# A change to a kernel

A Trainium2 kernel in Tile. Each change is traced through the code before it is run; then its result is given, and at the end why.

## The inputs

From the reference program:

~~~python
D_MODEL = 1024
BATCH = 1
SEQ = 2048
DEPTH = 1
DEC_BATCH = 8
DEC_SEQ = 8
PAST_LEN = 16384
PAGE_SIZE = 128
MIX_WIDTH = D_MODEL
SGU_WIDTH = MIX_WIDTH // 2
SGU_GROUPS = 8
SGU_GROUP_DIM = SGU_WIDTH // SGU_GROUPS
SGU_CHUNK = 128
RET_WIDTH = MIX_WIDTH - SGU_WIDTH
RET_HEADS = 4
RET_DK = RET_WIDTH // RET_HEADS
RET_DV = RET_WIDTH // RET_HEADS
RET_CHUNK = 128
ROPE_THETA = 10000.0
PLE_DIM = 256
RMS_EPS = 1e-6
LN_EPS = 1e-5
IN_WIDTH = 3 * SGU_WIDTH + RET_HEADS * (2 * RET_DK + 2 * RET_DV)
kernel_name = "hybrid_sgu_retention_decode_step"
_drawn_inputs = setup_inputs
def setup_inputs(seed: int = 0) -> dict:
    key = jax.random.key(seed)
    ks = jax.random.split(key, 16)
    f32 = jnp.float32
    nrm = lambda k, shape, s: jax.random.normal(k, shape, f32) * s
    return {
        "x_prompt": nrm(ks[0], (BATCH, SEQ, D_MODEL), 1.0),
        "x_sample": nrm(ks[1], (DEC_BATCH, DEC_SEQ, D_MODEL), 1.0),
        "state_ret": nrm(ks[2], (DEPTH, DEC_BATCH, RET_HEADS, RET_DK, RET_DV), 0.5),
        "p_prompt": nrm(ks[3], (DEPTH, BATCH, SEQ, PLE_DIM), 1.0),
        "p_sample": nrm(ks[4], (DEPTH, DEC_BATCH, DEC_SEQ, PLE_DIM), 1.0),
        "w_in": nrm(ks[5], (DEPTH, D_MODEL, IN_WIDTH), D_MODEL ** -0.5),
        "w_out": nrm(ks[6], (DEPTH, MIX_WIDTH, D_MODEL), MIX_WIDTH ** -0.5),
        "norm_pre": 1.0 + nrm(ks[7], (DEPTH, D_MODEL), 0.05),
        "norm_post": 1.0 + nrm(ks[8], (DEPTH, D_MODEL), 0.05),
        "sgu_w": nrm(ks[9], (DEPTH, SGU_GROUPS, SGU_CHUNK, SGU_CHUNK), SGU_CHUNK ** -0.5),
        "sgu_b": 1.0 + nrm(ks[10], (DEPTH, SGU_GROUPS, SGU_CHUNK), 0.1),
        "sgu_ln": 1.0 + nrm(ks[11], (DEPTH, SGU_WIDTH), 0.05),
        "ret_gn": 1.0 + nrm(ks[12], (DEPTH, RET_HEADS * RET_DV), 0.05),
        "w_ple_proj": nrm(ks[13], (DEPTH, PLE_DIM, D_MODEL), PLE_DIM ** -0.5),
        "w_ple_gate": nrm(ks[14], (DEPTH, D_MODEL, D_MODEL), D_MODEL ** -0.5),
    }
def setup_inputs(seed=0):
    import zlib
    import numpy as np
    out = dict(_drawn_inputs(seed))
    spreads = {}
    factors = {}
    for name, (base, spread) in spreads.items():
        noise = np.random.default_rng([zlib.crc32(name.encode()), seed]).standard_normal(out[name].shape)
        drawn = base * np.exp(spread * noise) if base else spread * noise
        out[name] = __import__('jax').numpy.asarray(drawn.astype(out[name].dtype))
    for name, factor in factors.items():
        out[name] = (out[name] * factor).astype(out[name].dtype)
    return out
~~~

## The kernel

This version passes the check below. Parts that the changes do not touch are left out, as marked.

~~~python
import heapq
import math
from contextlib import ExitStack
import numpy as np
import concourse.bacc as bacc
import concourse.bass as bass
import concourse.tile as tile
from concourse import bass_utils, mybir
from concourse._compat import with_exitstack
F32 = mybir.dt.float32
F32R = mybir.dt.float32r
BF16 = mybir.dt.bfloat16
AF = mybir.ActivationFunctionType
ALU = mybir.AluOpType
ENG = mybir.EngineType
P = 128
D = 1024
KD = 8
NT = 16
TS = 64
SB = 8
SL = 8
PAST = 16384
HEADS = 4
DK = 128
G = 8
RMS_EPS = 1e-6
LN_EPS = 1e-5
GELU_C = math.sqrt(2.0 / math.pi)
GELU_A = 0.044715
SAMPLE = NT
GAMMA = [1.0 - 2.0 ** (-5.0 - h) for h in range(HEADS)]
PH_T = 104
PH_S = 114
PH_U = 74
PH_O = 138
LAG_L = 14
LAG_O = 30
LAG_D = 12
LAG_W = 14
WARM = 36
F_A = 7
F_B = 20
F_0 = 10
F_U = 22
SLOTS = 101
class Stream:
    def __init__(self):
        self.count = 0
        self.live = []
        self.seq = 0
        self.events = []
    def at(self, count, fn):
        self.seq += 1
        heapq.heappush(self.events, (count, self.seq, fn))
    def later(self, lag, fn):
        self.at(self.count + lag, fn)
    def start(self, gen, lag=0):
        self.seq += 1
        item = [self.count + lag, self.seq, gen]
        self.live.append(item)
        return item
    def _step(self, item):
        try:
            lag = next(item[2])
            item[0] = self.count + (lag or 0)
        except StopIteration:
            self.live.remove(item)
    def _due(self):
        while self.events and self.events[0][0] <= self.count:
            heapq.heappop(self.events)[2]()
    def tick(self):
        self.count += 1
        self._due()
        for item in sorted((i for i in self.live if i[0] <= self.count), key=lambda i: (i[0], i[1])):
            self.pe = False
            self._step(item)
            if self.pe:
                break
    def finish(self, item):
        while item in self.live:
            self._step(item)
    def drain(self):
        while self.live or self.events:
            self.tick()
@with_exitstack
def hybrid_step(ctx: ExitStack, tc: tile.TileContext, a: dict):
    nc = tc.nc
    V, S, GP, PE, SY = nc.vector, nc.scalar, nc.gpsimd, nc.tensor, nc.sync
    const = ctx.enter_context(tc.tile_pool(name="const", bufs=1))
    ring = ctx.enter_context(tc.tile_pool(name="ring", bufs=SLOTS))
    work = ctx.enter_context(tc.tile_pool(name="work", bufs=2))
    ps_main = ctx.enter_context(tc.tile_pool(name="ps_main", bufs=4, space=bass.MemoryType.PSUM))
    ps_side = ctx.enter_context(tc.tile_pool(name="ps_side", bufs=4, space=bass.MemoryType.PSUM))
    dram = ctx.enter_context(tc.tile_pool(name="dram", bufs=1, space=bass.MemoryType.DRAM))
    uid = [0]
    def name(s):
        uid[0] += 1
        return f"{s}_{uid[0]}"
    def slot(label, shape, dt=F32):
        return ring.tile(shape, dt, tag="slot", name=name(label))
    def wtile(shape, dt=F32):
        return slot("W", shape, dt)
    def xhalves(shape, dt=F32, label="X"):
        return [slot(label, shape, dt) for _ in range(2)]
    def t2k(shape, dt=F32):
        return slot("t2", shape, dt)
    def t1k(shape, dt=F32):
        return slot("t1", shape, dt)
    def block_rows(n):
        return work.tile([P, D], F32, tag="bt", name=name("bt"), bufs=2)[0:n]
    def tiny(w):
        return work.tile([P, w], F32, tag="tiny", name=name("ti"), bufs=16)
    def zbank():
        return ps_main.tile([P, 512], F32, tag="z", name=name("z"))
    def sbank():
        return ps_side.tile([P, 512], F32, tag="s", name=name("s"))
    f = lambda ap: ap.bitcast(F32)
    specs = dict(npre=[P, KD], mask=[P, HEADS, P], tril=[P, P], cols=[P, 16], sbias=[P, G], retgn=[P, 4], sbias_s=[TS, G], mask_s=[TS, TS], maskb=[P, SB])
    cst = {k: const.tile(s, F32, name="c_" + k) for k, s in specs.items()}
    npre, mask, tril, cols, sbias, retgn, sbias_s, mask_s, maskb = (cst[k] for k in specs)
    wk = {False: cols[:, 0:4], True: cols[0:TS, 4:8]}
    epsd = {False: cols[:, 8:12], True: cols[0:TS, 12:16]}
    rsall = const.tile([P, NT + 1, 6], F32, name="rsall")
    factors = const.tile([P, 3], F32, name="factors")
    for i, v in enumerate((0.5, math.sqrt(GELU_A), GELU_C)):
        GP.memset(factors[:, i : i + 1], v)
    nhalf = const.tile([P, 2], F32, name="nhalf")
    GP.memset(nhalf, -0.5)
    zero = const.tile([P, P], BF16, name="zero")
    GP.memset(zero, 0.0)
    warm = const.tile([P, 1], F32, name="warm")
    S.activation(out=warm, in_=nhalf[:, 0:1], func=AF.Tanh)
    mixT = [dram.tile([4 if t < NT else 2, P, KD, 32], F32, name=f"mixT{t}") for t in range(NT + 1)]
    x2T = [dram.tile([4 if t < NT else 2, P, KD, 32], F32, name=f"x2T{t}") for t in range(NT + 1)]
    xsum = [
        {k: [dram.tile([P, 4, P], F32, name=f"x{k}{j}{i}") for i in "hl"] for k in ("S1", "S2", "S3", "S4")} for j in range(NT // 2)
    ]
    x2d = [dram.tile([P if t < NT else TS, D], F32, name=f"x2d{t}") for t in range(NT + 1)]
    st = Stream()
    np_ = lambda t: TS if t == SAMPLE else P
    def store(dst, src, q=None):
        st.later(LAG_D, lambda: (q or SY).dma_start(out=dst, in_=src))
    def blocks(tile_, src, n):
        parts = src if isinstance(src, list) else [src]
        out = tile_.rearrange("p (b k r) -> p b k r", b=4, r=32)
        by_k, k = out.rearrange("p b k r -> p k b r"), 0
        for part in parts:
            nk = part.shape[1] // P
            V.transpose(out=by_k[:, k : k + nk], in_=part.rearrange("p (k b r) -> p k b r", b=4, r=32))
            k += nk
        return out
    def scatter(dst, src, n, qu=None):
        def go(q):
            (qu or SY).dma_start(
                out=dst[q].rearrange("(b c) k r -> c b k r", b=4), in_=src[32 * q : 32 * q + 32]
            )
        for q in range(n // 32):
            st.later(LAG_D + 3 * q, lambda q=q: go(q))
    def mm(out, l, r, start, stop, again=False):
        st.pe = True
        PE.matmul(out, lhsT=l, rhs=r, start=start, stop=stop, skip_group_check=again)
    def weight_pass(specs):
        table, steps = {}, []
        for spec in specs:
            cell = []
            def load(spec=spec, cell=cell):
                raw = wtile([P, 512])
                SY.dma_start(out=raw, in_=spec[2])
                cell.append(raw)
            def high(spec=spec, cell=cell):
                raw, sc = cell[0], spec[3]
                hi = wtile([P, 512], F32R)
                if sc is None:
                    S.copy(out=hi, in_=raw)
                else:
                    S.activation(out=hi, in_=raw, func=AF.Copy, scale=sc)
                cell.append(hi)
            def low(spec=spec, cell=cell):
                (raw, hi), sc = cell, spec[3]
                lo = wtile([P, 512], F32R)
                if sc is None:
                    V.tensor_tensor(out=lo, in0=raw, in1=f(hi), op=ALU.subtract)
                else:
                    V.scalar_tensor_tensor(out=lo, in0=raw, scalar=sc, in1=f(hi), op0=ALU.mult, op1=ALU.subtract)
                table[spec[0], spec[1]] = (hi, lo)
                cell.clear()
            steps.append((load, high, low))
        return table, steps
    def fill(steps, counts):
        for (load, high, low), c in zip(steps, counts):
            st.at(c - LAG_W, load)
            st.at(c, high)
            st.at(c + 3, low)
    def in_specs(groups):
        return [(g, k, a["w_in"][g, k], npre[:, k : k + 1]) for g in groups for k in range(KD)]
# ... lines 197 to 212 left out
    def load_xT(t):
        src = a["xsT"] if t == SAMPLE else a["xT"][t]
        raw = xhalves([P, 4, np_(t)])
        for h in range(2):
            SY.dma_start(out=raw[h], in_=src[:, 4 * h : 4 * h + 4, :])
        return raw
    def load_tok(t):
        src = a["xs"] if t == SAMPLE else a["x"][t]
        raw = xhalves([P, 512])
        for h in range(2):
            SY.dma_start(out=raw[h][0 : np_(t)], in_=src[:, 512 * h : 512 * h + 512])
        return raw
    def main_mms(t, ops, table, g, ks, bank):
# ... lines 226 to 228 left out
        for i, k in enumerate(ks):
            first, last = i == 0, i == n - 1
            if t == SAMPLE:
                out.append(lambda k=k, first=first: mm(bank[0], op(0, k), table[g, k][0], first, False))
                out.append(lambda k=k, last=last: mm(bank[0], op(0, k), table[g, k][1], False, last))
            else:
                out.append(lambda k=k, first=first: mm(bank[0], op(0, k), table[g, k][0], first, False))
                out.append(lambda k=k: mm(bank[0], op(0, k), table[g, k][1], False, False))
                out.append(lambda k=k, last=last: mm(bank[0], op(1, k), table[g, k][0], False, last))
        return out
    def result_of(t, bank):
        yield 1
        if t != SAMPLE:
            return bank
        c = t2k([TS, 512])
        S.copy(out=c, in_=bank[TS:P, :])
        yield 3
        V.tensor_tensor(out=c, in0=bank[0:TS, :], in1=c, op=ALU.add)
        yield 3
        return c
    def rms_scale(out, ssq, n, scale):
        GP.tensor_scalar(out=out, in0=ssq, scalar1=scale, scalar2=RMS_EPS, op0=ALU.mult, op1=ALU.add)
        GP.tensor_tensor(out=out, in0=out, in1=nhalf[0:n, 0:1], op=ALU.pow)
    sgu = {}
    def sgu_weights():
        raw = xhalves([P, 4, P])
        for h in range(2):
            SY.dma_start(out=raw[h], in_=a["sguT"][:, 4 * h : 4 * h + 4, :])
        yield 20
        his, los = xhalves([P, 4, P], F32R), xhalves([P, 4, P], F32R)
        for h in range(2):
            V.tensor_tensor(out=raw[h], in0=raw[h], in1=tril.unsqueeze(1).broadcast_to([P, 4, P]), op=ALU.mult)
            yield 3
            S.copy(out=his[h], in_=raw[h])
            yield 3
            V.tensor_tensor(out=los[h], in0=raw[h], in1=f(his[h]), op=ALU.subtract)
        sgu["w"] = (his, los)
    def sgu_norm():
        lnw = work.tile([P, 512], F32, tag="lc", name="lnw", bufs=1)
        SY.dma_start(out=lnw, in_=a["sgu_ln"])
        sgu["ln"] = lnw
    def sgu_weights_sample():
        raw = t2k([TS, G, TS])
        SY.dma_start(out=raw, in_=a["sguT_s"])
        yield 16
        V.tensor_tensor(out=raw, in0=raw, in1=mask_s.unsqueeze(1).broadcast_to([TS, G, TS]), op=ALU.mult)
        sgu["ws"] = raw
    def gelu(src, t):
        n = np_(t)
        g = t2k([P, 512])[0:n]
        S.activation(out=g, in_=src, func=AF.Square, scale=rsall[0:n, t, 4:5])
        yield 4
        V.scalar_tensor_tensor(out=g, in0=g, scalar=1.0, in1=src, op0=ALU.add, op1=ALU.mult)
        yield 4
        S.activation(out=g, in_=g, func=AF.Tanh, scale=rsall[0:n, t, 5:6])
        yield 4
        V.scalar_tensor_tensor(out=g, in0=g, scalar=1.0, in1=src, op0=ALU.add, op1=ALU.mult)
        return g
    sbatch = {}
    su_ = {}
    def s_post(t, part, bank):
        n = np_(t)
        src = yield from result_of(t, bank)
        rsh, s2 = rsall[0:n, t, 3:4], rsall[0:n, t, 2:3]
        b = t // 4
        if part == 0:
# ... lines 295 to 300 left out
            fc = tiny(1)[0:n]
            GP.tensor_tensor(out=fc, in0=mv[:, 1:2], in1=rsall[0:n, t, 1:2], op=ALU.add)
            GP.tensor_tensor(out=fc, in0=fc, in1=nhalf[0:n, 0:1], op=ALU.pow)
            yield 6
            V.tensor_scalar(out=w, in0=w, scalar1=mv[:, 0:1], scalar2=fc, op0=ALU.subtract, op1=ALU.mult)
            yield 2
            GP.tensor_tensor(out=w, in0=w, in1=sgu["ln"][0:n], op=ALU.mult)
            yield 7
            if t == SAMPLE:
                store(a["o_sguv"], w)
                sbatch["v", b] = w
            else:
# ... lines 313 to 317 left out
                for q in range(4):
# ... lines 319 to 321 left out
                    yield 1
                    GP.tensor_tensor(out=los[q][:, :, t % 4, :], in0=i, in1=f(o), op=ALU.subtract)
        elif part == 1:
            su_[t] = yield from gelu(src, t)
        else:
            th = t2k([P, 512])[0:n]
            S.activation(out=th, in_=src, func=AF.Tanh, scale=rsh)
            yield 4
            V.scalar_tensor_tensor(out=th, in0=th, scalar=1.0, in1=src, op0=ALU.add, op1=ALU.mult)
# ... lines 331 to 373 left out
        for h in range(2):
            yield 2
            for i in range(2):
                bt = blocks(t2k([P, 512]), [us[h][c][:, i, :] for c in range(2)], P)
                scatter(mixT[4 * b + 2 * h + i][:, :, 0:4, :], bt, P)
                yield 3
    def sgu_sample(uu):
        v = sbatch.pop(("v", SAMPLE // 4))
        ps = sbank()
        for g in range(G):
            c = slice(64 * g, 64 * g + 64)
            mm(ps[0:TS, c], sgu["ws"][:, g, :], v[:, c], True, True)
            yield 0
        yield 1
        for g in range(G):
            c = slice(64 * g, 64 * g + 64)
            V.scalar_tensor_tensor(
                out=uu[:, c], in0=ps[0:TS, c], scalar=sbias_s[:, g : g + 1], in1=uu[:, c], op0=ALU.add, op1=ALU.mult
            )
        scatter(mixT[SAMPLE][:, :, 0:4, :], blocks(t2k([TS, 512]), uu, TS), TS)
    def rms_of_x(t, tok):
        n = np_(t)
        acc2 = tiny(2)[0:n]
        for h in range(2):
            S.activation(out=tok[h][0:n], in_=tok[h][0:n], func=AF.Square, accum_out=acc2[:, h : h + 1])
        yield 6
        r = rsall[0:n, t, 0:1]
        acc = tiny(1)[0:n]
        GP.tensor_tensor(out=acc, in0=acc2[:, 0:1], in1=acc2[:, 1:2], op=ALU.add)
        GP.tensor_scalar(out=acc, in0=acc, scalar1=1.0 / D, scalar2=RMS_EPS, op0=ALU.mult, op1=ALU.add)
        GP.tensor_tensor(out=r, in0=acc, in1=nhalf[0:n, 0:1], op=ALU.pow)
        GP.tensor_tensor(out=rsall[0:n, t, 3:6], in0=factors[0:n], in1=r.broadcast_to([n, 3]), op=ALU.mult)
        GP.tensor_scalar(out=rsall[0:n, t, 1:2], in0=acc, scalar1=4.0 * LN_EPS, scalar2=None, op0=ALU.mult)
        GP.tensor_tensor(out=rsall[0:n, t, 2:3], in0=rsall[0:n, t, 3:4], in1=rsall[0:n, t, 3:4], op=ALU.mult)
    ret = {}
    def r_qk(t, pr, bank, done=False):
        base = st.count - 24
        n = np_(t)
        smp = t == SAMPLE
        src = (bank if done else (yield from result_of(t, bank)))[0:n]
        rs = rsall[0:n, t, 0:1]
        cs = ret.pop(("cs", t))
        v8 = src.rearrange("p (x c) -> p x c", c=64)
        t1, t2 = t2k([P, 4, 2, 64])[0:n], t2k([P, 4, 2, 64])[0:n]
        cosb = cs[0:n, 0:64].unsqueeze(1).broadcast_to([n, 8, 64])
        sinb = cs[0:n, 64:128].unsqueeze(1).broadcast_to([n, 8, 64])
        V.scalar_tensor_tensor(out=t1.rearrange("p x y c -> p (x y) c"), in0=v8, scalar=rs, in1=cosb, op0=ALU.mult, op1=ALU.mult)
        V.scalar_tensor_tensor(out=t2.rearrange("p x y c -> p (x y) c"), in0=v8, scalar=rs, in1=sinb, op0=ALU.mult, op1=ALU.mult)
        yield 6
        qk = t2k([P, 4, 2, 64])[0:n]
        GP.tensor_tensor(out=qk[:, :, 0, :], in0=t1[:, :, 0, :], in1=t2[:, :, 1, :], op=ALU.subtract)
        GP.tensor_tensor(out=qk[:, :, 1, :], in0=t1[:, :, 1, :], in1=t2[:, :, 0, :], op=ALU.add)
        qk = qk.rearrange("p x y c -> p x (y c)")
        w = wk[smp][:, 2 * pr : 2 * pr + 2].unsqueeze(2).broadcast_to([n, 2, P])
        GP.tensor_tensor(out=qk[:, 2:4, :], in0=qk[:, 2:4, :], in1=w, op=ALU.mult)
        ret["k", t] = qk
        ret["at", t] = st.count
        yield 10
        bt = blocks(t2k([P, 512])[0:n], qk.rearrange("p x c -> p (x c)"), n)
        qkT = dram.tile([n // 32, P, 4, 32], F32, tag=f"qkT{n}", name=name("qkT"), bufs=4)
        scatter(qkT, bt, n)
        yield max(0, base + PH_T - LAG_L - st.count)
        raw = t2k([P, n // 32, 4, 32])
        SY.dma_start(out=raw, in_=qkT.rearrange("a p k r -> p a k r"))
        yield LAG_L
        T = t2k([P, 4, n])
        S.copy(out=T.rearrange("p k (a r) -> p a k r", r=32), in_=raw)
        ret["T", t] = (T, st.count + 3)
    def r_vg(t, pr, bank, done=False):
        n = np_(t)
        base = st.count - 48
        src = (bank if done else (yield from result_of(t, bank)))[0:n]
        rs, rsh = rsall[0:n, t, 0:1], rsall[0:n, t, 3:4]
        v = t1k([P, 2, P])[0:n]
        S.activation(out=v.rearrange("p h e -> p (h e)"), in_=src[:, 0:256], func=AF.Copy, scale=rs)
        g = t1k([P, 256])[0:n]
        S.activation(out=g, in_=src[:, 256:512], func=AF.Tanh, scale=rsh)
        yield 4
        V.scalar_tensor_tensor(out=g, in0=g, scalar=1.0, in1=src[:, 256:512], op0=ALU.add, op1=ALU.mult)
        yield max(0, base + PH_U - st.count)
        while ("k", t) not in ret or st.count < ret["at", t] + F_U:
            yield 2
        yield from (r_sample if t == SAMPLE else r_tile)(t, pr, v, g)
    def r_scores(t, msk):
        n = np_(t)
        while ("T", t) not in ret or st.count < ret["T", t][1]:
            yield 2
        T = ret["T", t][0]
        ret["scored"] = st.count
        ps = sbank()[0:n, 0 : 2 * n].rearrange("p (h c) -> p h c", h=2)
        for h in range(2):
            mm(ps[:, h, :], T[:, 2 + h, :], T[:, h, :], True, True)
            yield 0
        yield 1
        s = t1k([P, 2, n])[0:n]
        V.tensor_tensor(out=s, in0=ps, in1=msk, op=ALU.mult)
        ret["S", t] = s
    def r_norm(t, pr, ps, g):
        n = np_(t)
        smp = t == SAMPLE
        yield 1
        stt = tiny(12).rearrange("p (h s) -> p h s", h=2)[0:n]
        mv = tiny(4).rearrange("p (h s) -> p h s", h=2)[0:n]
        for h in range(2):
            V.bn_stats(out=stt[:, h, :], in_=ps[:, h, :])
        for h in range(2):
            V.bn_aggr(out=mv[:, h, :], in_=stt[:, h, :])
        yield 3
        hs = slice(2 * pr, 2 * pr + 2)
        fc = tiny(2)[0:n]
        GP.tensor_tensor(out=fc, in0=mv[:, :, 1], in1=epsd[smp][:, hs], op=ALU.add)
        GP.tensor_tensor(out=fc, in0=fc, in1=nhalf[0:n], op=ALU.pow)
        GP.tensor_scalar(out=fc, in0=fc, scalar1=rsall[0:n, t, 3:4], scalar2=None, op0=ALU.mult)
        yield 6
        o = t1k([P, 2, P])[0:n]
# ... lines 489 to 493 left out
        yield 3
        GP.tensor_tensor(out=o, in0=o, in1=g.rearrange("p (h e) -> p h e", h=2), op=ALU.mult)
        yield 4
        bt = blocks(t1k([P, 256])[0:n], o.rearrange("p h e -> p (h e)"), n)
        scatter(mixT[t][:, :, 4 + 2 * pr : 6 + 2 * pr, :], bt, n)
    def r_tile(t, pr, v, g):
        while ret.get(("turn", pr), 0) != t:
            yield 2
        base = st.count - PH_U
        qk = ret.pop(("k", t))
        pu = sbank()[:, 0:256].rearrange("p (h e) -> p h e", h=2)
        for h in range(2):
            mm(pu[:, h, :], qk[:, 2 + h, :], v[:, h, :], True, True)
            yield 0
        yield 1
# ... lines 509 to 513 left out
        else:
            for h in range(2):
# ... lines 516 to 518 left out
                )
        if t == NT - 1:
            yield 2
            for h in range(2):
                S.mul(out=new[:, h, :], in_=new[:, h, :], mul=GAMMA[2 * pr + h] ** -P)
            store(a["o_stp"][:, 2 * pr : 2 * pr + 2, :], new)
        else:
            ret["st"] = new
        yield max(0, base + PH_S - st.count)
        yield from r_scores(t, mask[:, 2 * pr : 2 * pr + 2, :])
        T = ret.pop(("T", t))[0]
        yield max(0, max(base + PH_O, ret["scored"] + 22) - st.count)
        s = ret.pop(("S", t))
        po = sbank()[:, 0:256].rearrange("p (h e) -> p h e", h=2)
# ... lines 533 to 539 left out
    def r_sample_state(pr):
        ret["maskq"] = wtile([P, SB, TS])
        SY.dma_start(out=ret["maskq"], in_=a["maskq"])
        for h in range(2):
            sts, split = [], []
            for q in range(2):
                s = wtile([P, 4, P])
                SY.dma_start(out=s, in_=a["state"][2 * pr + h, q])
                yield 20
                S.mul(out=s, in_=s, mul=GAMMA[2 * pr + h] ** SL)
                sts.append(s)
                for j in range(2):
                    c = wtile([P, 2, 2, P], F32R)
                    i = s[:, 2 * j : 2 * j + 2, :]
                    S.copy(out=c[:, :, 0, :], in_=i)
                    yield 3
                    V.tensor_tensor(out=c[:, :, 1, :], in0=i, in1=f(c[:, :, 0, :]), op=ALU.subtract)
                    split.append(c)
            yield 4
            ret["sst", h] = (sts, split)
    def masked_queries(qs):
        out = []
        for q in range(2):
            z = wtile([P, 4, 2, TS], F32R)
            for i in range(2):
                GP.tensor_tensor(
                    out=z[:, :, i, :],
                    in0=f(qs[:, i, :]).unsqueeze(1).broadcast_to([P, 4, TS]),
                    in1=ret["maskq"][:, 4 * q : 4 * q + 4, :],
                    op=ALU.mult,
# ... lines 570 to 573 left out
    def r_sample(t, pr, v, g):
        yield max(0, ret["sample", pr] - st.count)
        yield from r_scores(t, mask_s.unsqueeze(1).broadcast_to([TS, 2, TS]))
        T, qk = ret.pop(("T", t))[0], ret.pop(("k", t))
        zs = []
        for h in range(2):
# ... lines 580 to 598 left out
        S.copy(out=o, in_=po[TS:P])
# ... lines 600 to 603 left out
        kc, vc = wtile([P, 2, P], F32R), wtile([P, 4, P], F32R)
        k = qk[:, 2:4, :]
        S.copy(out=kc[0:TS], in_=k)
        S.copy(out=vc[0:TS, 0:2, :], in_=v)
        S.copy(out=vc[TS:P, 0:2, :], in_=v)
# ... lines 609 to 612 left out
        def by_batch(n, i, q):
            z = wtile([P, 4, P], F32R)[0:n]
            GP.tensor_tensor(
                out=z,
                in0=f(vc[0:n, i, :]).unsqueeze(1).broadcast_to([n, 4, P]),
                in1=maskb[0:n, 4 * q : 4 * q + 4].unsqueeze(2).broadcast_to([n, 4, P]),
                op=ALU.mult,
            )
            return z.rearrange("p b e -> p (b e)")
# ... lines 622 to 640 left out
    PRODUCTS = {
# ... lines 642 to 644 left out
    ORDER = ("m1", "m5", "u2", "c12", "u3", "c21", "c11")
    RETENTION = ("m1", "m5", "c11", "u2", "c12", "c21", "u3")
    def fast_weights(src, scale=None):
        table, raws, jobs = {}, {}, []
        def load(r, c, k):
            raw = slot("wraw", [P, 512])
            SY.dma_start(out=raw, in_=src(c, 4 * r + k))
            raws[r, c, k] = raw
        def scaled(r, c, k):
            sc = scale and scale(4 * r + k)
            if sc is not None:
                S.mul(out=raws[r, c, k], in_=raws[r, c, k], mul=sc)
        def job(key, k, raw, needs=(), total=None):
            cell = []
            def high():
                hi = slot("W", [P, 512], F32R)
                S.copy(out=hi, in_=raw())
                cell.append(hi)
            def low():
                lo = slot("W", [P, 512], F32R)
                V.tensor_tensor(out=lo, in0=raw(), in1=f(cell[0]), op=ALU.subtract)
                table[key, k] = (cell[0], lo)
                cell.clear()
            jobs.append(([lambda n=n: load(*n) for n in needs], [lambda n=n: scaled(*n) for n in needs], total, high, low))
        def combine(dst, x, y, op):
            V.tensor_tensor(out=raws[dst], in0=raws[x], in1=raws[y], op=op)
# ... lines 671 to 689 left out
    def fast_fill(jobs, counts):
        for (loads, scales, total, high, low), c in zip(jobs, counts):
            for fn in loads:
                st.at(c - 8 - LAG_W, fn)
            for fn in scales:
                st.at(c - 9, fn)
            if total:
                st.at(c - 7, total)
            st.at(c, high)
            st.at(c + 4, low)
    class Fast:
        first = False
        order = ORDER
        def __init__(self, tiles, tab, source, post, begin, aside, more):
            self.tiles, self.tab, self.source, self.post_, self.begin_ = tiles, tab, source, post, begin
            self.aside, self.more = aside, more
            self.sample = tiles[0] == SAMPLE
            self.raw, self.ops = {}, {}
            self.length = (32 if self.sample else 84) + sum(len(c) for c in aside)
        def load(self):
            for i, h in ((0, 0), (0, 1)) if self.sample else ((0, 0), (1, 0), (1, 1), (0, 1)):
                t = self.tiles[i]
                raw = slot("X", [P, np_(t) // 32, 4, 32])
                SY.dma_start(out=raw, in_=self.source[t].rearrange("a p k r -> p a k r")[:, :, 4 * h : 4 * h + 4, :])
                self.raw[i, h] = raw
        def split(self, key, raw):
            if self.sample:
                cat = slot("A", [P, 4, P], F32R)
                hi, lo, ops = cat[:, :, 0:TS], cat[:, :, TS:P], (cat,)
            else:
                hi, lo = ops = slot("A", [P, 4, P], F32R), slot("A", [P, 4, P], F32R)
            if raw.shape[1] != 4 or len(raw.shape) == 4:
                hi, lo = (o.rearrange("p k (a r) -> p a k r", r=32) for o in (hi, lo))
            S.copy(out=hi, in_=raw)
            yield 4
            V.tensor_tensor(out=lo, in0=raw, in1=f(hi), op=ALU.subtract)
            self.ops[key] = ops
        def total(self, x, y, op):
            out = slot("sum", [P, 4, 4, 32])
            V.tensor_tensor(out=out, in0=x, in1=y, op=op)
            return out
# ... lines 731 to 755 left out
        def begin(self):
            if self.begin_:
                self.begin_(self.tiles)
        def need(self, key):
            while key not in self.ops:
                assert self.prepping in st.live
                st._step(self.prepping)
        def main(self):
            return self.main_sample() if self.sample else self.main_pair()
# ... lines 765 to 772 left out
                        def go(x=x, y=y, b=b, k=k, j=j, new=new):
                            self.need(x)
                            start, stop = k == 0 and j == 0, k == 3 and j == 2
                            if start and new:
                                banks[b] = zbank() if b in "ac" else sbank()
                            hi, lo = self.ops[x]
                            wh, wl = self.tab[y, k]
                            mm(banks[b], (hi, hi, lo)[j][:, k, :], (wh, wl, wh)[j], start and new, stop, not new)
# ... lines 781 to 785 left out
        def after(self, p, banks):
            t0, t1 = self.tiles
            c = self.parts = getattr(self, "parts", {})
            yield 1
            def copy(key, b):
                c[key] = slot("C", [P, 512])
                S.copy(out=c[key], in_=banks[b])
            def add(key, b, t, part):
                V.tensor_tensor(out=c[key], in0=banks[b], in1=c[key], op=ALU.add)
                st.start(self.post_(t, part, c[key]), 1)
# ... lines 796 to 836 left out
                        def go(i=i, x=x, y=y, b=b, k=k, j=j):
                            self.need(x)
                            first, last = i < 2 and k == 0 and j == 0, k == 3 and j == 1
                            if first:
                                banks[b] = zbank()
                            mm(banks[b], self.ops[x][0][:, k, :], self.tab[y, k][j], first, last, i >= 2)
# ... lines 843 to 847 left out
    def spill_sums(j):
# ... lines 849 to 857 left out
        ]
        for key, raw, total in todo:
            total()
            yield 8
# ... lines 862 to 865 left out
            yield 10
            for o, d in zip((hi, lo), xsum[j][key]):
                store(d, f(o))
            yield 14
    class FastR(Fast):
        def __init__(self, tiles, tab, pr, order):
            self.pr, self.order = pr, order
            Fast.__init__(self, tiles, tab, None, self.finished, None, [], None)
        def finished(self, t, part, src):
            return (r_vg, r_qk)[part](t, self.pr, src, True)
        def load(self):
            for t in self.tiles:
                cs = work.tile([P, P], F32, tag="cs", name=name("cs"), bufs=5)
                SY.dma_start(out=cs[0 : np_(t)], in_=a["cs"][t, 0 : np_(t)])
                ret["cs", t] = cs
        def prep(self):
# ... lines 882 to 891 left out
            def fetch(x):
                if x in half:
                    i, h = half[x]
                    raws[x] = slot("X", [P, 4, P])
                    SY.dma_start(out=raws[x], in_=a["xT"][self.tiles[i]][:, 4 * h : 4 * h + 4, :])
                else:
                    ops = slot("A", [P, 4, P], F32R), slot("A", [P, 4, P], F32R)
                    for o, d in zip(ops, xsum[self.tiles[0] // 2][x]):
                        SY.dma_start(out=f(o), in_=d)
                    self.ops[x] = ops
            fetch(keys[0])
# ... lines 903 to 915 left out
    def c1_post(t, part, bank):
        src = (yield from result_of(t, bank))[0 : np_(t)]
# ... lines 918 to 922 left out
        junk = t2k([P, 512])[0:n]
        S.activation(out=junk, in_=src, func=AF.Square, accum_out=acc[:, part : part + 1])
        if part == 0:
            return
        yield 5
        r = tiny(1)[0:n]
        GP.tensor_tensor(out=r, in0=acc[:, 0:1], in1=acc[:, 1:2], op=ALU.add)
        rms_scale(r, r, n, 1.0 / D)
        yield 6
# ... lines 932 to 944 left out
    def c2_begin(tiles):
        def load():
            for t in tiles:
                for g in (1, 0):
                    tl = slot("x2", [P, 512])[0 : np_(t)]
                    SY.dma_start(out=tl, in_=x2d[t][:, 512 * g : 512 * g + 512])
                    c2["x2", t, g] = tl
        st.later(40 if 15 in tiles else 68, load)
    def c2_operands(tiles):
        raws = []
        for t in tiles:
            raw = t1k([P, 2, P])[:, :, 0 : np_(t)]
            SY.dma_start(out=raw, in_=(a["psT"] if t == SAMPLE else a["pT"][t]))
            raws.append(raw)
        yield 14
# ... lines 960 to 970 left out
    def c2_post(t, g, src):
        th = src[0 : np_(t)]
        S.activation(out=th, in_=th, func=AF.Tanh, scale=0.5)
        c2["th", t, g] = th
        yield 1
# ... lines 976 to 992 left out
                def go(k=k, j=j):
                    ops = c2["p", t]
                    if k == j == 0:
                        bank[0] = sbank()
                    wh, wl = tabP[g, k]
                    l, r, n = ((ops[0], (wh, wl)[j], 2) if t == SAMPLE else ((ops[0], ops[0], ops[1])[j], (wh, wl, wh)[j], 3))
                    mm(bank[0], l[:, k, :], r, k == j == 0, k == 1 and j == n - 1)
# ... lines 1000 to 1002 left out
    class Unit:
        def __init__(self, kind, tiles, tables, pr=None):
            self.kind, self.tiles, self.tab, self.pr = kind, tiles, tables, pr
            self.raw, self.ops = {}, {}
            self.first = False
            full = tiles[0] != SAMPLE
            self.length = {"S": 72 if full else 48, "R": 48 if full else 32, "C": 48 if full else 32}[kind] * len(tiles)
        def load(self):
            for t in self.tiles:
                if self.kind == "C":
                    self.raw[t] = xhalves([P, np_(t) // 32, 4, 32])
                    for h in range(2):
                        src = mixT[t].rearrange("a p k r -> p a k r")[:, :, 4 * h : 4 * h + 4, :]
                        SY.dma_start(out=self.raw[t][h], in_=src)
                    continue
                self.raw[t] = load_xT(t)
                if self.kind == "R":
                    cs = work.tile([P, P], F32, tag="cs", name=name("cs"), bufs=5)
                    SY.dma_start(out=cs[0 : np_(t)], in_=a["cs"][t, 0 : np_(t)])
                    ret["cs", t] = cs
                else:
                    self.raw["tok", t] = load_tok(t)
        def prep(self):
            for t in self.tiles:
                self.ops[t] = yield from split_cols(self.raw.pop(t), t, GP if self.kind == "S" else V)
                if self.kind == "S":
                    yield 2
                    yield from rms_of_x(t, self.raw["tok", t])
                    if t == SAMPLE:
                        st.start(sgu_weights_sample())
        def begin(self):
            if self.kind == "C":
                t = self.tiles[0]
                def load():
                    c1["tok", t] = load_tok(t)
                st.later(20, load)
        def main(self):
            kind, seq = self.kind, []
            def group(t, ops, g, ks, post, new_bank=zbank):
                bank = [None]
                mms = main_mms(t, ops, self.tab, g, ks, bank)
                first = mms[0]
                def begin():
                    bank[0] = new_bank()
                    first()
                out = [(c, None) for c in [begin] + mms[1:]]
                out[-1] = (out[-1][0], lambda: st.start(post(bank[0])))
                return out
            opsof = lambda key: _Lazy(self.ops, key)
            if kind == "S":
                for part in range(3):
# ... lines 1054 to 1058 left out
                    if len(per) == 1:
                        seq += per[0]
                    else:
                        for k in range(KD):
                            for p in per:
                                seq += p[3 * k : 3 * k + 3]
            elif kind == "C":
                t = self.tiles[0]
                for g in range(2):
                    seq += group(t, opsof(t), g, range(KD), lambda b, g=g: c1_post(t, g, b))
            else:
                t, pr = self.tiles[0], self.pr
                seq += group(t, opsof(t), 3 + 2 * pr, range(KD), lambda b: r_qk(t, pr, b))
                seq += group(t, opsof(t), 4 + 2 * pr, range(KD), lambda b: r_vg(t, pr, b))
            return seq
    class _Lazy:
        def __init__(self, d, k):
            self.d, self.k = d, k
        def __getitem__(self, i):
            return self.d[self.k] if i == 0 else None
    order = list(range(8)) + [SAMPLE] + list(range(8, NT))
    pairs = [[2 * j, 2 * j + 1] for j in range(NT // 2)]
    tabS, fillS = weight_pass(in_specs([1, 0, 2]))
    class Remap:
        def __getitem__(self, gk):
            return tabS[[1, 0, 2][gk[0]], gk[1]]
    tabR0, stepsR0 = weight_pass(in_specs([3, 4]))
    tabR1, jobsR1 = fast_weights(lambda c, k: a["w_in"][6 - c, k], lambda k: npre[:, k : k + 1])
    tabC1, stepsC1 = weight_pass([(g, k, a["w_out"][g, k], retgn[:, k - 4 : k - 3] if k > 3 else None) for g in range(2) for k in range(KD)])
    tabC2, jobsC2 = fast_weights(lambda c, k: a["w_gate"][c, k])
    tabP, stepsP = weight_pass([(g, k, a["w_ple"][g, k], None) for g in range(2) for k in range(2)])
    unitsS = [Unit("S", [0, 1, 2], Remap())] + [Unit("S", [t], Remap()) for t in order[3:]]
    unitsS[0].first = True
    unitsR0 = [Unit("R", [t], tabR0, 0) for t in [0, 1, 2, SAMPLE] + list(range(3, NT))]
    unitsR1 = [FastR(p, tabR1, 1, RETENTION if j else ORDER) for j, p in enumerate(pairs)] + [FastR([SAMPLE], tabR1, 1, ORDER)]
    unitsC1 = [Unit("C", [t], tabC1) for t in list(range(9)) + [SAMPLE] + list(range(9, NT))]
    unitsC2, before = [], []
    for j, tiles in enumerate(pairs[:4] + [[SAMPLE]] + pairs[4:]):
        aside = [ple_products(*tg) for tg in before]
        if tiles[0] == SAMPLE:
            before = [(SAMPLE, 1), (SAMPLE, 0)]
        else:
            t0, t1 = tiles
            before = [(t0, 1), (t1, 1), (t1, 0), (t0, 0)]
        if j == 8:
            own = [ple_products(*tg) for tg in before]
            aside = (aside + [[]] * 4)[0:4] + [own[0], own[1] + own[2] + own[3]]
        unitsC2.append(Fast(tiles, tabC2, x2T, c2_post, c2_begin, aside, c2_operands))
    units = unitsS + unitsR0 + unitsR1 + unitsC1 + unitsC2
    begin, c = {}, 0
    for u in units:
        begin[u] = c
        c += u.length
    with tc.manual_schedule(engines={ENG.PE, ENG.SP, ENG.Activation, ENG.DVE, ENG.Pool}):
        idle = sbank()
        for _ in range(WARM):
            PE.matmul(idle[:, 0:P], lhsT=zero, rhs=zero, start=True, stop=True)
        u0 = units[0]
        for t in u0.tiles:
            u0.ops[t] = [(slot("A", [P, 4, P], F32R), slot("A", [P, 4, P], F32R)) for _ in range(2)]
        def x_part(t, q):
            s = slice(2 * q, 2 * q + 2)
            raw = t1k([P, 2, P])
            SY.dma_start(out=raw, in_=a["xT"][t, :, s, :])
            hi, lo = u0.ops[t][q // 2]
            s = slice(2 * (q % 2), 2 * (q % 2) + 2)
            S.copy(out=hi[:, s, :], in_=raw)
            GP.tensor_tensor(out=lo[:, s, :], in0=raw, in1=f(hi[:, s, :]), op=ALU.subtract)
        for q in range(4):
            for j in range(2):
                load, high, low = fillS[2 * q + j]
                x_part(u0.tiles[j], q)
                load()
                if q == j == 0:
                    SY.dma_start(out=npre, in_=a["npre"])
                high()
                low()
            x_part(u0.tiles[2], q)
        def first_rms(t):
            tok = load_tok(t)
            st.start(rms_of_x(t, tok), 10)
        for j in range(16):
            st.at(F_A * j + F_0, fillS[8 + j][0])
            st.at(F_A * j + F_B + F_0, fillS[8 + j][1])
            st.at(F_A * j + F_B + F_0 + 3, fillS[8 + j][2])
        for j in range(3):
            st.at(24 + 14 * j, lambda j=j: first_rms(j))
        st.at(66, sgu_norm)
        for j, key in enumerate(list(specs)[1:]):
            st.at(90 + 5 * j, lambda key=key: SY.dma_start(out=cst[key], in_=a[key]))
        st.start(sgu_weights(), 150)
        first8 = lambda u2: [begin[u2] + 12 * j for j in range(8)]
        fill(stepsR0, [begin[unitsS[-1]] + 8 + 4 * j for j in range(8)] + [begin[unitsS[-1]] + 40 + 5 * j for j in range(8)])
        for j in range(NT // 2):
            st.start(spill_sums(j), 350 + 190 * j)
        last = begin[unitsR0[-1]]
        fast_fill(jobsR1, [last - 22 * (17 - j) for j in range(17)] + [last + 8 + 9 * j for j in range(11)])
        last = begin[unitsR1[-2]]
        fill(stepsC1, [last - 80 + 20 * j for j in range(6)] + [last + 44 + 8 * j for j in range(10)])
        for pr, u in ((0, unitsR0[3]), (1, unitsC1[1])):
            ret["sample", pr] = begin[u] + (PH_U if pr == 0 else 0)
            st.start(r_sample_state(pr), begin[u] - 96)
        last = begin[unitsC1[-1]]
        fast_fill(jobsC2, [last - 20 * (21 - j) for j in range(21)] + [last + 8 + 10 * j for j in range(7)])
        fill(stepsP, [last + 90 + 10 * j for j in range(4)])
        def c1_norm():
            ret["npost"] = xhalves([P, 512], label="npost")
            for h in range(2):
                SY.dma_start(out=ret["npost"][h], in_=a["npost"][:, 512 * h : 512 * h + 512])
        st.at(begin[unitsC1[0]] - 20, c1_norm)
        def start_prep(u):
            u.prepping = st.start(u.prep())
        for i, u in enumerate(units):
            if i == 0:
                continue
            if isinstance(u, FastR):
                lead = 48, 46
            elif isinstance(u, Fast):
                lead = 92, 54
            elif i == 1:
                lead = begin[u] - 118, begin[u] - 136
            elif i == 2:
                lead = begin[u] - 202, begin[u] - begin[units[1]]
            else:
                lead = begin[u] - begin[units[i - 2]], begin[u] - begin[units[i - 1]]
            st.at(begin[u] - lead[0], u.load)
            st.at(begin[u] - lead[1], lambda u=u: start_prep(u))
        for i, u in enumerate(units):
            assert st.count == begin[u]
            if isinstance(u, Unit) and i:
                st.finish(u.prepping)
            u.begin()
            for c, hook in u.main():
# ... lines 1192 to 1196 left out
def host_layout(x_prompt, x_sample, state_ret, p_prompt, p_sample, w_in, w_out, norm_pre, norm_post,
                sgu_w, sgu_b, sgu_ln, ret_gn, w_ple_proj, w_ple_gate):
    c = np.ascontiguousarray
    A = lambda v: np.asarray(v)
    x = A(x_prompt)[0].reshape(NT, P, D)
    xs = A(x_sample).reshape(TS, D)
    arr = {}
    arr["x"] = c(x)
    arr["xs"] = c(xs)
    arr["xT"] = c(x.reshape(NT, P, KD, P).transpose(0, 3, 2, 1))
    arr["xsT"] = c(xs.reshape(TS, KD, P).transpose(2, 1, 0))
    w = A(w_in)[0]
    groups = [w[:, 0:512], w[:, 512:1024], w[:, 1024:1536]]
    for pr in range(2):
# ... lines 1211 to 1217 left out
    rep = lambda v: c(np.tile(A(v)[0][None], (P, 1)))
# ... lines 1219 to 1222 left out
    arr["sguT_s"] = c(np.tile(sw[:, :SL, :SL].transpose(2, 0, 1), (SB, 1, SB)))
    sb = A(sgu_b)[0]
    arr["sbias"] = c(sb.T)
    arr["sbias_s"] = c(np.tile(sb[:, :SL].T, (SB, 1)))
    s0 = A(state_ret)[0]
    arr["state"] = c(s0.reshape(2, 4, HEADS, DK, DK).transpose(2, 0, 3, 1, 4))
    arr["pT"] = c(A(p_prompt)[0, 0].reshape(NT, P, 2, P).transpose(0, 3, 2, 1))
    arr["psT"] = c(A(p_sample)[0].reshape(TS, 2, P).transpose(2, 1, 0))
    return arr
def constants():
    arr = {}
    ex = -np.arange(64, dtype=np.float32) / np.float32(64)
    inv = (10000.0 ** ex.astype(np.float64)).astype(np.float32)
    cs = np.zeros((NT + 1, P, P), np.float32)
    for t in range(NT + 1):
        pos = np.arange(P) + P * t if t < NT else PAST + np.arange(P) % SL
        ang = (pos.astype(np.float32)[:, None] * inv[None]).astype(np.float64)
        cs[t, :, 0:64], cs[t, :, 64:128] = np.cos(ang), np.sin(ang)
# ... lines 1241 to 1249 left out
    arr["maskb"] = (j[:, None] % TS // SL == np.arange(SB)[None]).astype(np.float32)
    arr["maskq"] = np.ascontiguousarray(np.broadcast_to(arr["maskb"].T[None, :, 0:TS], (P, SB, TS)))
    cols = np.zeros((P, 16), np.float64)
    for o, (idx, cl, more) in enumerate(((j, P, P), (j % SL, SL, 0))):
        cols[:, 4 * o : 4 * o + 4] = gam[None] ** (more + cl - 1.0 - idx[:, None]) * DK ** -0.5
        cols[:, 8 + 4 * o : 12 + 4 * o] = LN_EPS / gam[None] ** (2.0 * (idx[:, None] - cl + 1.0))
    arr["cols"] = cols.astype(np.float32)
    return arr
OUTS = {
    "o_y": (NT, P, D),
    "o_ys": (TS, D),
    "o_stp": (DK, HEADS, DK),
# ... lines 1262 to 1264 left out
def kernel(**inputs):
# ... lines 1266 to 1269 left out
    for k, v in arrays.items():
        aps[k] = nc.dram_tensor(k, v.shape, mybir.dt.from_np(v.dtype), kind="ExternalInput").ap()
    for k, shp in OUTS.items():
        aps[k] = nc.dram_tensor(k, shp, F32, kind="ExternalOutput").ap()
    with tile.TileContext(nc) as tc:
        hybrid_step(tc, aps)
    if not nc.is_finalized():
        nc.finalize()
    res = bass_utils.run_bass_kernel_spmd(nc, [arrays], core_ids=[0])
    out = res.results[0]
    y = np.asarray(out["o_y"]).reshape(1, NT * P, D)
    ys = np.asarray(out["o_ys"]).reshape(SB, SL, D)
    stp = np.ascontiguousarray(np.asarray(out["o_stp"]).transpose(1, 0, 2))[None, None]
# ... lines 1283 to 1286 left out
~~~

## The check

Each version is built for the chip and then run in the instruction-level simulator with its race detector on. The run must end, and the outputs must be finite and agree with the reference within bounds. A version can fail by a data race, a semaphore race, a deadlock, NaN or inf, wrong values, a read of memory that it has not written, or a refusal by the build. The simulator fills memory that was never written with NaN and refuses most reads of bytes that still belong to an earlier tile. Tile gives a tile its slot at its first write; tiles of one tag take their slots in the order in which the code first writes them, while other ready work may be reordered; a deadlock over slots is found when the kernel is built. The race detector takes semaphore waits and drains, with what follows from them, as order. Queue order serves between TensorE's matmuls and transposes, except in the row-tile case below; on another engine it does not order a compute instruction's write after an earlier compute instruction's read, whatever the distance. It also counts as data races, when nothing orders them, two engines on one PSUM bank and 32-partition quadrant, reads included; two matmuls from different row tiles of one tiling mode into one bank and quadrant; and two Pool instructions in which different Q7 cores both read or both write the same 16 partitions, the cores being counted from each operand's start partition. A wait on an engine's compute instruction covers its earlier compute instructions. Most reads of SBUF or PSUM bytes last written under another tensor's name are refused, padding included.

## Change 1, to the kernel above

~~~diff
--- before.py
+++ after.py
@@ -30,10 +30,10 @@
 GELU_A = 0.044715
 SAMPLE = NT
 GAMMA = [1.0 - 2.0 ** (-5.0 - h) for h in range(HEADS)]
-PH_T = 104
-PH_S = 114
+PH_T = 108
+PH_S = 122
 PH_U = 74
-PH_O = 138
+PH_O = 146
 LAG_L = 14
 LAG_O = 30
 LAG_D = 12
@@ -121,7 +121,7 @@
     npre, mask, tril, cols, sbias, retgn, sbias_s, mask_s, maskb = (cst[k] for k in specs)
     wk = {False: cols[:, 0:4], True: cols[0:TS, 4:8]}
     epsd = {False: cols[:, 8:12], True: cols[0:TS, 12:16]}
-    rsall = const.tile([P, NT + 1, 6], F32, name="rsall")
+    rsall = const.tile([P, NT + 1, 10], F32, name="rsall")
     factors = const.tile([P, 3], F32, name="factors")
     for i, v in enumerate((0.5, math.sqrt(GELU_A), GELU_C)):
         GP.memset(factors[:, i : i + 1], v)
@@ -404,12 +404,12 @@
         GP.tensor_tensor(out=r, in0=acc, in1=nhalf[0:n, 0:1], op=ALU.pow)
         GP.tensor_tensor(out=rsall[0:n, t, 3:6], in0=factors[0:n], in1=r.broadcast_to([n, 3]), op=ALU.mult)
         GP.tensor_scalar(out=rsall[0:n, t, 1:2], in0=acc, scalar1=4.0 * LN_EPS, scalar2=None, op0=ALU.mult)
+        GP.tensor_tensor(out=rsall[0:n, t, 6:10], in0=wk[t == SAMPLE], in1=r.broadcast_to([n, 4]), op=ALU.mult)
         GP.tensor_tensor(out=rsall[0:n, t, 2:3], in0=rsall[0:n, t, 3:4], in1=rsall[0:n, t, 3:4], op=ALU.mult)
     ret = {}
     def r_qk(t, pr, bank, done=False):
         base = st.count - 24
         n = np_(t)
-        smp = t == SAMPLE
         src = (bank if done else (yield from result_of(t, bank)))[0:n]
         rs = rsall[0:n, t, 0:1]
         cs = ret.pop(("cs", t))
@@ -424,8 +424,6 @@
         GP.tensor_tensor(out=qk[:, :, 0, :], in0=t1[:, :, 0, :], in1=t2[:, :, 1, :], op=ALU.subtract)
         GP.tensor_tensor(out=qk[:, :, 1, :], in0=t1[:, :, 1, :], in1=t2[:, :, 0, :], op=ALU.add)
         qk = qk.rearrange("p x y c -> p x (y c)")
-        w = wk[smp][:, 2 * pr : 2 * pr + 2].unsqueeze(2).broadcast_to([n, 2, P])
-        GP.tensor_tensor(out=qk[:, 2:4, :], in0=qk[:, 2:4, :], in1=w, op=ALU.mult)
         ret["k", t] = qk
         ret["at", t] = st.count
         yield 10
@@ -443,9 +441,11 @@
         n = np_(t)
         base = st.count - 48
         src = (bank if done else (yield from result_of(t, bank)))[0:n]
-        rs, rsh = rsall[0:n, t, 0:1], rsall[0:n, t, 3:4]
+        rsh = rsall[0:n, t, 3:4]
         v = t1k([P, 2, P])[0:n]
-        S.activation(out=v.rearrange("p h e -> p (h e)"), in_=src[:, 0:256], func=AF.Copy, scale=rs)
+        for h in range(2):
+            w = rsall[0:n, t, 6 + 2 * pr + h : 7 + 2 * pr + h]
+            S.activation(out=v[:, h, :], in_=src[:, P * h : P * h + P], func=AF.Copy, scale=w)
         g = t1k([P, 256])[0:n]
         S.activation(out=g, in_=src[:, 256:512], func=AF.Tanh, scale=rsh)
         yield 4
@@ -1089,7 +1089,7 @@
     tabP, stepsP = weight_pass([(g, k, a["w_ple"][g, k], None) for g in range(2) for k in range(2)])
     unitsS = [Unit("S", [0, 1, 2], Remap())] + [Unit("S", [t], Remap()) for t in order[3:]]
     unitsS[0].first = True
-    unitsR0 = [Unit("R", [t], tabR0, 0) for t in [0, 1, 2, SAMPLE] + list(range(3, NT))]
+    unitsR0 = [Unit("R", [t], tabR0, 0) for t in list(range(5)) + [SAMPLE] + list(range(5, NT))]
     unitsR1 = [FastR(p, tabR1, 1, RETENTION if j else ORDER) for j, p in enumerate(pairs)] + [FastR([SAMPLE], tabR1, 1, ORDER)]
     unitsC1 = [Unit("C", [t], tabC1) for t in list(range(9)) + [SAMPLE] + list(range(9, NT))]
     unitsC2, before = [], []
@@ -1145,7 +1145,7 @@
             st.at(24 + 14 * j, lambda j=j: first_rms(j))
         st.at(66, sgu_norm)
         for j, key in enumerate(list(specs)[1:]):
-            st.at(90 + 5 * j, lambda key=key: SY.dma_start(out=cst[key], in_=a[key]))
+            st.at(16 if key == "cols" else 90 + 5 * j, lambda key=key: SY.dma_start(out=cst[key], in_=a[key]))
         st.start(sgu_weights(), 150)
         first8 = lambda u2: [begin[u2] + 12 * j for j in range(8)]
         fill(stepsR0, [begin[unitsS[-1]] + 8 + 4 * j for j in range(8)] + [begin[unitsS[-1]] + 40 + 5 * j for j in range(8)])
@@ -1154,8 +1154,8 @@
         last = begin[unitsR0[-1]]
         fast_fill(jobsR1, [last - 22 * (17 - j) for j in range(17)] + [last + 8 + 9 * j for j in range(11)])
         last = begin[unitsR1[-2]]
-        fill(stepsC1, [last - 80 + 20 * j for j in range(6)] + [last + 44 + 8 * j for j in range(10)])
-        for pr, u in ((0, unitsR0[3]), (1, unitsC1[1])):
+        fill(stepsC1, [last - 80 + 20 * j for j in range(6)] + [last + 60 + 7 * j for j in range(10)])
+        for pr, u in ((0, unitsR0[5]), (1, unitsC1[1])):
             ret["sample", pr] = begin[u] + (PH_U if pr == 0 else 0)
             st.start(r_sample_state(pr), begin[u] - 96)
         last = begin[unitsC1[-1]]
~~~

### Trace

1. The hunks in order.
 - Constants: `PH_T` 104→108, `PH_S` 114→122, `PH_O` 138→146. They set trace-order times of `r_qk` and `r_tile`, and so the lifetimes of slots in tag "slot", of `qkT` and of `sbank`.
 - `rsall`: last dimension 6→10, in the const pool.
 - `rms_of_x`: one more Pool `tensor_tensor`, writing `rsall[0:n, t, 6:10]` from `wk[...]` (a view of `cols`) and `r`.
 - `r_qk`: `smp` and the Pool multiply of `qk[:, 2:4, :]` by `w` are removed.
 - `r_vg`: one Copy activation over 256 columns becomes two over 128, each scaled by a column of `rsall[..., 6:10]`.
 - `unitsR0`: SAMPLE moves from index 3 to index 5; the `r_sample_state` anchor follows to `unitsR0[5]`.
 - The `cols` load moves to count 16.
 - `stepsC1`: the last ten fills move from `last + 44 + 8 * j` to `last + 60 + 7 * j`.

2. Is the mathematics kept when the weight moves from k to v? Before: k carried `rs*w`, v carried `rs`. Now k carries `rs` and v carries `r*w`. The tile's state term `mm(pu[:, h, :], qk[:, 2 + h, :], v[:, h, :], ...)` contracts over tokens on the partitions, and w is per token, so the product is the same. Scores are T_k contracted with T_q over features, giving tokens-of-k on the partitions; `V.tensor_tensor(out=s, in0=ps, in1=msk, op=ALU.mult)` then lacks w per key token. The product of S with v is partly left out, but S has the key token on its partitions, which is also v's partition, so a contraction there restores w. The query halves `qk[:, 0:2]` were never weighted.

3. Does the sample path keep its weight? `kc` is a copy of `qk[:, 2:4, :]`, and `vc` copies v to partitions 0–63 and 64–127. The state update pairs them per token, so w again moves across. The carried state is scaled by `GAMMA ** SL` independently. `wk[True]` is `cols[0:TS, 4:8]`, 64 rows, matching n=64. The lines 580–598 and 622–640 are left out, and nothing printed uses a weighted k alone.

4. Are the head indices right? pr=0: columns 6:7 and 7:8. pr=1: 8:9 and 9:10. `wk` has four columns, one per head, and the old code took `2*pr : 2*pr+2`. They agree, and 10 columns bound the last index.

5. Is `cols` written before the new first read? `st.at(16, ...)` traces the DMA at count 16. `first_rms(0)` fires at 24 and starts `rms_of_x` with lag 10, so Square is at 34 and, after `yield 6`, the Pool ops are at 40. Tiles 1 and 2 are at about 54 and 68. At the old time, 90 + 5·2 = 100, the read would have preceded the write; the move to 16 closes that. Other units' preparation comes later still. The SP queue issues in order, and Tile adds the wait for completion.

6. Is the added Pool instruction legal and ordered? Both inputs and the output are in SBUF, fp32, start partition 0, so each Q7 core stays on its own partitions. `r` was written by the `pow` two Pool instructions earlier, and the `factors` multiply already reads it the same way. Writes of columns 6:10 overlap neither 3:6, 1:2 nor 2:3. Readers in `r_vg` for tile t come after the S unit of t in trace order; SAMPLE's S unit also precedes all of R0.

7. Activations: `scale=w` is a [n,1] fp32 SBUF operand, which the Trainium skill allows as a per-partition pointer. `src` may be PSUM (R unit) or an SBUF part (FastR); both are readable by ScalarE. The two halves cover all 256 columns of v. The name `rs` is no longer needed in `r_vg`; `smp` has no remaining use in `r_qk`, whose body is fully printed.

8. The removed Pool multiply rewrote qk in place. Later readers `blocks(...)` and the `pu` matmul still depend on the two rotation writes of the same tile, so their waits remain.

9. SBUF space. Ring: 101·2048 = 206848 bytes. Const before: 3024 for the specs, 408 for rsall, 12+8+256+4, which is 3712. Work, visible, before padding: lc 2048, tiny 16·48 = 768, cs 5·512 = 2560, so 5376. The sum is 215936, above 208 KiB (212992), yet the earlier version builds; thus the allocator's limit here is larger, at most 224 KiB = 229376. With `bt` used (8192) the sum is 224128, leaving 5248 before padding. Growth is 17·16 = 272 bytes. The exact remainder rests partly on unseen `work` tiles, but 272 bytes is small.

10. Retention times. For an R unit, base = begin: pu at 74, raw T load at 108−14 = 94, T copied at 108, ready at 111, scores at 122, po at max(146, about 122+22). So T precedes scores by 11, where before 107 preceded 114 by 7. `ret["scored"]` is read directly after that generator's own scores, so it holds that count.

11. PSUM side banks: with period 48, pu of t+1 lands at 48+74 = 122, the same count as the scores of t. Can four banks run out? Each step that issues matmuls breaks the tick, so they interleave, and the pu, scores and po banks are each first read one or two ticks later (`yield 1`, then the vector read). About two or three banks are live; the readers do not sit behind the blocked matmul in a cycle that printed lines show.

12. `qkT`: written about base+52, read at 94, one per 48 counts, so two at most are live.

13. Ring slots: v, g, T, S and the state tiles live 8 counts longer at most, v from about 48 to 146. At one tile per 48 counts that averages under one extra slot, perhaps two or three at a peak. Opposite to this, the last C1 weights (raw, hi, lo) are made 16 down to 7 counts later, which lowers the peak at the end of R1. The sample in R0 now begins at 240 into R0 (count 1440) against 144; its state load begins at 1344 and takes 13 slots. The R1 weight jobs begin loading around 752−374−22 = 356 into R0, so the sample's tail meets the first of them, and `spill_sums(6)` at 1490 overlaps it too. At that time most S work has ended. The total live count cannot be formed, since `prep`, `spill_sums` and `r_sample` are partly left out; a deadlock over 101 slots stays the main open risk.

14. Are the C1 weights in time? C1 begins at last+84+32 = last+116. Step 6 is ready at 63 and used at 116+18 = 134; the last, j=9, is ready at 60+63+3 = 126 and used at 116+24+21 = 161. All lookups of `table[g, k]` succeed.

15. Does later po let a C load precede a mixT store? Tile 15 stores around last+200, and its C unit starts at last+116 + about 15·48. The pr=1 sample anchor stays `begin[unitsC1[1]]`, and its C unit is index 9, so that store also precedes the load. `unitsR0[5]` is SAMPLE in [0,1,2,3,4,SAMPLE,...], so `ret["sample", 0]` matches. The `turn` order covers only tiles 0…15, whose order is unchanged.

16. Weighing: no data, index or order fault was found. The riskiest new access is the read of `cols` in `rms_of_x`, closed by the load `16 if key == "cols"`. The remaining doubt is slot pressure from longer lifetimes and the moved sample, which would show as a deadlock at build. The forecast is a pass.

Verdict before the run: it passes the check (chance of passing: 77 in 100).

### Result

The version passed the check.

## Why change 1 passed

A near version read memory that it had not written, or went out of bounds:

~~~text
RuntimeError: Attempt to read data for sbuf tensor c_cols_75 (id: 9) accessed memory that's uninitialized
~~~

From that version to this one:

~~~diff
--- before.py
+++ after.py
@@ -1146,5 +1146,5 @@
         st.at(66, sgu_norm)
         for j, key in enumerate(list(specs)[1:]):
-            st.at(90 + 5 * j, lambda key=key: SY.dma_start(out=cst[key], in_=a[key]))
+            st.at(16 if key == "cols" else 90 + 5 * j, lambda key=key: SY.dma_start(out=cst[key], in_=a[key]))
         st.start(sgu_weights(), 150)
         first8 = lambda u2: [begin[u2] + 12 * j for j in range(8)]
~~~

The change moves the first use of `cols` forward. Before, `wk` was read only in `r_qk`, in the R units that follow the S units (count 1200 and later), and `epsd` only in `r_norm`; a load at 90 + 5·2 = 100 was early enough. Now `in0=wk[t == SAMPLE]` is read in `rms_of_x`. `first_rms` fires at 24, 38 and 52; each starts that generator with lag 10, and its `yield 6` puts the new Pool multiply at about 40, 54 and 68.

The near version differs only in the load line, which leaves `cols` at 100. Three reads are then written before the DMA that fills the tile, so there is no earlier write for them to wait on, and the run stops at `c_cols_75` "uninitialized". With `16 if key == "cols"` the DMA comes before all three reads, and Tile makes the Pool reads wait for it. The rule comes from the message and the check: a compute read like this one, of memory that was never written, is refused. That the multiply in `rms_of_x` is the reader follows from the code, since the message names only the tensor.

The weight itself passes soundly from k to v: both carry the same token on the partitions in the `pu` product, and the four columns 6:10 match the four heads.

On a chip. No chip run of this version is shown, and a pass in the simulator leaves that open.

The trace in hindsight. Step 5 decided it: old load at 100, new at 16, reads at about 40, 54 and 68, all confirmed; the near version's message shows the failure that it foresaw for the old time. One false detail, in step 6: "written by the `pow` two Pool instructions earlier". It is three earlier; the `factors` multiply and the `tensor_scalar` into column 1 stand between, and the conclusion holds. Other counts recomputed agree, among them 215936 and 5248 bytes, 13 state slots, 1440, 356 and last+116. Steps 2, 3, 11 and 13 rested partly on left-out lines. The pass settles, for the build and the simulator, the doubts over ring slots, PSUM banks and SBUF space.

To carry over. When a change makes an earlier routine read a constant tile, compare the trace time of that tile's load with the first new read, counting start lags and yields, and not with the old reader's time.
